# A change to a kernel

A Trainium2 kernel in raw Bass for eight cores. Each change is traced through the code before it is run; then its result is given, and at the end why.

## The inputs

From the reference program:

~~~python
D_MODEL = 2048
BATCH = 4
SEQ = 2048
DEPTH = 4
N_A_LAYERS = DEPTH // 2
N_B_LAYERS = DEPTH - N_A_LAYERS
CHUNK = 128
A_GROUPS = 8
A_HALF = D_MODEL
HEAD_DIM = 64
N_HEADS = D_MODEL // HEAD_DIM
N_KV_HEADS = N_HEADS // 8
WINDOW = 128
BLOCK = WINDOW
N_BUCKETS = 32
MAX_DISTANCE = 128
D_FF = ((8 * D_MODEL // 3 + 255) // 256) * 256
RMS_EPS = 1e-5
NEG_INF = -1e30
kernel_name = "yoco_gmlp_swa_sink_hybrid"
def setup_inputs(seed: int = 0) -> dict:
    key = jax.random.key(seed)
    ks = jax.random.split(key, 24)
    f32 = jnp.float32
    out_scale = (2.0 * DEPTH) ** -0.5
    def nrm(k, shape, scale):
        return jax.random.normal(k, shape, f32) * scale
    kv_dim = 2 * N_KV_HEADS * HEAD_DIM
    return {
        "x": nrm(ks[0], (BATCH, SEQ, D_MODEL), 1.0),
        "mix_norm": 1.0 + nrm(ks[1], (DEPTH, D_MODEL), 0.1),
        "ffn_norm": 1.0 + nrm(ks[2], (DEPTH, D_MODEL), 0.1),
        "a_w_in": nrm(ks[3], (N_A_LAYERS, D_MODEL, 2 * A_HALF), D_MODEL ** -0.5),
        "a_norm_v": 1.0 + nrm(ks[4], (N_A_LAYERS, A_HALF), 0.1),
        "a_w_s": nrm(ks[5], (N_A_LAYERS, A_GROUPS, CHUNK, CHUNK), CHUNK ** -0.5),
        "a_b_s": 1.0 + nrm(ks[6], (N_A_LAYERS, A_GROUPS, CHUNK), 0.1),
        "a_w_out": nrm(ks[7], (N_A_LAYERS, A_HALF, D_MODEL), A_HALF ** -0.5 * out_scale),
        "kv_norm": 1.0 + nrm(ks[8], (D_MODEL,), 0.1),
        "w_kv": nrm(ks[9], (D_MODEL, kv_dim), D_MODEL ** -0.5),
        "b_kv": nrm(ks[10], (kv_dim,), 0.02),
        "b_w_q": nrm(ks[11], (N_B_LAYERS, D_MODEL, N_HEADS * HEAD_DIM), D_MODEL ** -0.5),
        "b_b_q": nrm(ks[12], (N_B_LAYERS, N_HEADS * HEAD_DIM), 0.02),
        "b_sinks": nrm(ks[13], (N_B_LAYERS, N_HEADS), 1.0),
        "b_w_o": nrm(ks[14], (N_B_LAYERS, N_HEADS * HEAD_DIM, D_MODEL), (N_HEADS * HEAD_DIM) ** -0.5 * out_scale),
        "b_b_o": nrm(ks[15], (N_B_LAYERS, D_MODEL), 0.02),
        "rel_bias": nrm(ks[16], (N_BUCKETS, N_HEADS), 0.5),
        "ffn_w_gate": nrm(ks[17], (DEPTH, D_MODEL, D_FF), D_MODEL ** -0.5),
        "ffn_w_up": nrm(ks[18], (DEPTH, D_MODEL, D_FF), D_MODEL ** -0.5),
        "ffn_w_down": nrm(ks[19], (DEPTH, D_FF, D_MODEL), D_FF ** -0.5 * out_scale),
        "final_norm": 1.0 + nrm(ks[20], (D_MODEL,), 0.1),
    }
~~~

## The kernel

This version passes the check below. Parts that the changes do not touch are left out, as marked.

~~~python
import math
from collections import deque
from contextlib import ExitStack
import numpy as np
import concourse.bass as bass
import concourse.mybir as mybir
from concourse.bass_utils import run_bass_kernel_spmd
F32 = mybir.dt.float32
BF16 = mybir.dt.bfloat16
AF = mybir.ActivationFunctionType
ALU = mybir.AluOpType
AX = mybir.AxisListType
D = 2048
KC = 16
DFF = 5632
NSC = 11
EPS = 1e-5
NMAIN = 1024
NHALO = 128
NSLOT = 4
MASKV = -30000.0
C_MIX = 0
C_FFN = 64
C_KV = 128
C_FIN = 144
C_NV = 160
C_BQ = 192
C_BO = 224
C_BK = 256
NCOL = 260
class Grp:
    def __init__(self, kind, t0, n):
        self.kind, self.t0, self.n = kind, t0, n
        self.a0 = t0 if kind == "h" else NHALO + t0
        self.tiles = [self.a0 // 128 + i for i in range(n // 128)]
        self.key = (kind, t0)
G01 = [Grp("h", 0, 128), Grp("m", 0, 512), Grp("m", 512, 512)]
G23 = [Grp("m", 0, 512), Grp("m", 512, 512)]
class Plan:
    ENG = ("pe", "act", "dve", "pool", "sp")
    def __init__(self, nc, stack):
        self.nc, self.stack = nc, stack
        self.sems = []
        self.lists = {e: [] for e in self.ENG}
        self.waited = {e: {} for e in self.ENG}
        self.cnt = {}
        self.esem = {}
        for e in self.ENG:
            self.esem[e] = self.new_sem("s_" + e)
            self.cnt[e] = 0
    def new_sem(self, name):
        s = self.stack.enter_context(self.nc.semaphore(name))
        self.sems.append(s)
        return len(self.sems) - 1
    def wait(self, eng, tok):
        if tok is None:
            return
        si, val = tok
        if eng == "pe" and si == self.esem["pe"]:
            return
        if self.waited[eng].get(si, 0) >= val:
            return
        self.waited[eng][si] = val
        self.lists[eng].append(("w", si, val))
    def op(self, eng, fn, deps=(), ms=True, inc=None):
        for d in deps:
            if isinstance(d, list):
                for dd in d:
                    self.wait(eng, dd)
            else:
                self.wait(eng, d)
        if inc is not None:
            self.lists[eng].append(("o", fn, inc[0], inc[1]))
            return None
        if ms:
            self.cnt[eng] += 1
            self.lists[eng].append(("o", fn, self.esem[eng], 1))
            return (self.esem[eng], self.cnt[eng])
        self.lists[eng].append(("o", fn, None, 0))
        return None
    def last(self, eng):
        return (self.esem[eng], self.cnt[eng]) if self.cnt[eng] else None
    def fence(self):
        return [self.last("pe"), self.last("act"), self.last("dve")]
    def replay(self, eng, e):
        for it in self.lists[eng]:
            if it[0] == "w":
                e.wait_ge(self.sems[it[1]], it[2])
            else:
                ins = it[1](e)
                if it[2] is not None:
                    ins.then_inc(self.sems[it[2]], it[3])
class Pool:
    def __init__(self, aps):
        self.aps = aps
        self.free = [None] * len(aps)
        self.nxt = 0
    def get(self):
        i = self.nxt
        self.nxt = (i + 1) % len(self.aps)
        return i, self.aps[i], self.free[i]
    def rel(self, i, tok):
        self.free[i] = tok
def build():
    nc = bass.Bass("TRN2", target_bir_lowering=False)
    def dram(name, shape, kind="ExternalInput"):
        return nc.dram_tensor(name, list(shape), F32, kind=kind).ap()
# ... lines 108 to 125 left out
    with ExitStack() as st:
        pl = Plan(nc, st)
        def sb(name, shape, dt):
            return st.enter_context(nc.sbuf_tensor(name, list(shape), dt))
# ... lines 130 to 134 left out
        cols = sb("cols_sb", [128, NCOL], F32)
# ... lines 136 to 139 left out
        A = sb("arenaA", [128, 18432], BF16)
        Bq = sb("arenaB", [128, 4608], BF16)
        Vt = sb("Vt", [128, 9, 260], BF16)
        T = sb("arenaT", [128, 6144], BF16)
        ps = st.enter_context(nc.psum_tensor("ps", [128, 8, 512], F32))
        ident_f = cst[:, 0:128]
        triu = cst[:, 128:256]
        def psf(b):
            return ps[:, b, :]
        def psb(b):
            return ps[:, b, :].bitcast(BF16)
        def f32view(t, off, n):
            return t[:, off:off + n].bitcast(F32)
        tbuf = [f32view(T, i * 1024, 1024) for i in range(6)]
# ... lines 154 to 156 left out
        class Banks:
            def __init__(self, ids):
                self.ids, self.nxt = ids, 0
            def get(self):
                for _ in range(len(self.ids)):
                    b = self.ids[self.nxt]
                    self.nxt = (self.nxt + 1) % len(self.ids)
                    if not banks_pending[b]:
                        banks_pending[b] = True
                        return b, banks_free[b]
                raise AssertionError("no free PSUM bank in pool")
            @staticmethod
            def rel(b, tok):
                banks_free[b] = tok
                banks_pending[b] = False
        banks = Banks(list(range(8)))
        sp_sems = [pl.new_sem(f"sp{i}") for i in range(8)]
        sp_n = [0]
        def sp_dma(out_ap, in_ap, deps=()):
            i = sp_n[0]
            sp_n[0] += 1
            si = sp_sems[i % 8]
            k = i // 8
            prev = (si, 16 * k) if k > 0 else None
            pl.op("sp", lambda e: e.dma_start(out=out_ap, in_=in_ap), deps=[prev] + list(deps), inc=(si, 16))
            return (si, 16 * (k + 1))
# ... lines 183 to 185 left out
        ring_nxt = [0]
        def ring_load(dmas, after=()):
            s = ring_nxt[0]
            ring_nxt[0] = (s + 1) % NSLOT
            t = ring_t[s]
            for dst_fn, src in dmas:
                dst = dst_fn(t)
                pl.op("pool", lambda e, dst=dst, src=src: e.dma_start(out=dst, in_=src),
                      deps=[ring_free[s], *after], inc=(ring_sem[s], 16))
                ring_fills[s] += 1
            return s, t, (ring_sem[s], 16 * ring_fills[s])
        def ring_rel(s, tok):
            ring_free[s] = tok
        def block(w, c0):
            return [(lambda t: t[:, :], w[c0 // 256])]
        def cview(t):
            return t[:, :].rearrange("p (k c) -> p k c", k=KC)
        def rview(t):
            return t[:, :].rearrange("p (j n) -> p j n", j=2)
        def hT(kc, g):
            return (hT_h if g.kind == "h" else hT_m)[:, kc, g.t0:g.t0 + g.n]
        def xnT(kc, g):
            return (xn_h if g.kind == "h" else xn_m)[:, kc, g.t0:g.t0 + g.n]
        def xn_tile(kc, t):
            return xn_h[:, kc, :] if t == 0 else xn_m[:, kc, (t - 1) * 128:t * 128]
        h_tok = {}
        xn_tok = {}
        scales = deque()
        t_ones = pl.op("dve", lambda e: e.memset(ones_b[:, :], 1.0 / D))
        epsc = small[:, 90:91]
        t_eps = pl.op("dve", lambda e: e.memset(epsc, EPS))
        def load_x(g, k0, nk, after=()):
            base = hT_h if g.kind == "h" else hT_m
            t_ld = sp_dma(base[:, k0:k0 + nk, g.t0:g.t0 + g.n], xin[:, k0:k0 + nk, g.a0:g.a0 + g.n], after)
            for kc in range(k0, k0 + nk):
                h_tok[(g.key, kc)] = t_ld
            return t_ld
        first_w = {}
        def load_w(cb, after):
            sl, tl, ld = ring_load(block(win_d[0], D + cb * 256), after)
            first_w[cb] = (sl, cview(tl), ld)
        load_x(G01[0], 0, KC)
        t_cols = sp_dma(cols[:, :], cols_d[:, :])
        load_w(0, [])
        x0 = [load_x(G01[1], k0, 4) for k0 in range(0, KC, 4)]
# ... lines 231 to 233 left out
        load_w(3, [x1[3]])
        t_x = x1[3]
        t_cst = sp_dma(cst[:, :], cst_d[:, :], [t_x])
        bq8 = sb("bq8", [128, 32], F32)
        t_bq8 = pl.op("dve", lambda e: e.tensor_scalar(out=bq8[:, :], in0=cols[:, C_BQ:C_BQ + 32], scalar1=0.125, scalar2=None,
                                                     op0=ALU.mult), deps=[t_cols])
        sums = {}
        sq_pend = deque()
        def norm_sq(g, kc):
            qi, sq, sqf = sqpool.get()
            t_sq = pl.op("act", lambda e: e.activation(out=sq[:, :g.n], in_=hT(kc, g), func=AF.Square),
                         deps=[sqf, h_tok[(g.key, kc)]])
            sq_pend.append((g, qi, sq, t_sq))
        def norm_mm(keep):
            while len(sq_pend) > keep:
                g, qi, sq, t_sq = sq_pend.popleft()
                if g.key not in sums:
                    b, bf = banks.get()
                    sums[g.key] = {"bank": b, "bf": bf, "n": 0}
                c = sums[g.key]
                t_mm = pl.op("pe", lambda e, g=g, sq=sq, b=c["bank"], k=c["n"]: e.matmul(
                    psf(b)[:, :g.n], lhsT=ones_b[:, :], rhs=sq[:, :g.n], start=(k == 0), stop=(k == KC - 1)),
                    deps=[t_sq, c["bf"], t_ones])
                c["n"] += 1
                c["t_mm"] = t_mm
                sqpool.rel(qi, t_mm)
        def norm_rs(g):
            c = sums[g.key]
            assert c["n"] == KC
            acc = psf(c["bank"])[:, :g.n]
            t_l = pl.op("act", lambda e: e.activation(out=acc, in_=acc, func=AF.Ln, bias=epsc, scale=1.0),
                        deps=[c["t_mm"], t_eps])
            c["t_rs"] = pl.op("act", lambda e: e.activation(out=acc, in_=acc, func=AF.Exp, scale=-0.5), deps=[t_l])
        def norm_scale(g, cbase, keep=False):
            c = sums[g.key]
            xn_tok.pop(g.key, None)
            def one(kc):
                t_x = pl.op("dve", lambda e: e.scalar_tensor_tensor(
                    out=xnT(kc, g), in0=hT(kc, g), scalar=cols[:, cbase + kc:cbase + kc + 1],
                    in1=psf(c["bank"])[:, :g.n], op0=ALU.mult, op1=ALU.mult),
                    deps=[c["t_rs"], t_cols, h_tok[(g.key, kc)], c.get("xn_free")])
                if kc == KC - 1:
                    xn_tok[g.key] = t_x
                    if not keep:
                        banks.rel(c["bank"], t_x)
                        del sums[g.key]
            for kc in range(KC):
                scales.append(lambda kc=kc: one(kc))
        def drip(n):
            for _ in range(min(n, len(scales))):
                scales.popleft()()
        def need_xn(g):
            while g.key not in xn_tok:
                scales.popleft()()
        half_tok = {}
        t_idb = []
        def norm_scale_halves(g, cbase):
            c = sums[g.key]
            base_h, base_x = (hT_h, xn_h) if g.kind == "h" else (hT_m, xn_m)
            width = min(256, g.n)
            def one(kc, c0):
                t_x = pl.op("dve", lambda e: e.scalar_tensor_tensor(
                    out=base_x[:, kc, g.t0 + c0:g.t0 + c0 + width], in0=base_h[:, kc, g.t0 + c0:g.t0 + c0 + width],
                    scalar=cols[:, cbase + kc:cbase + kc + 1], in1=psf(c["bank"])[:, c0:c0 + width],
                    op0=ALU.mult, op1=ALU.mult), deps=[c["t_rs"], t_cols, h_tok[(g.key, kc)]])
                if kc == KC - 1:
                    half_tok[(g.key, c0)] = t_x
                    if c0 + width == g.n:
                        xn_tok[g.key] = t_x
                        banks.rel(c["bank"], t_x)
                        del sums[g.key]
            for c0 in range(0, g.n, width):
                for kc in range(KC):
                    scales.append(lambda kc=kc, c0=c0: one(kc, c0))
        def need_tile(t):
            g = G01[0 if t == 0 else 1 if t <= 4 else 2]
            part = (g.key, 256 * ((t - g.tiles[0]) // 2))
            while g.key not in xn_tok and part not in half_tok:
                scales.popleft()()
            return half_tok.get(part, xn_tok.get(g.key))
        def accum(b, g, dc, t_mm, bias_col=None):
            n = g.n
            if bias_col is None:
                tok = pl.op("dve", lambda e: e.tensor_tensor(out=hT(dc, g), in0=psf(b)[:, :n], in1=hT(dc, g), op=ALU.add),
                            deps=[t_mm])
            else:
                tok = pl.op("dve", lambda e: e.scalar_tensor_tensor(
                    out=hT(dc, g), in0=psf(b)[:, :n], scalar=bias_col, in1=hT(dc, g), op0=ALU.add, op1=ALU.add),
                    deps=[t_mm])
            banks.rel(b, tok)
            h_tok[(g.key, dc)] = tok
            return tok
        class Project:
            def __init__(self, view_of, groups, mm, bias_of, norm):
                self.view_of, self.groups, self.mm = view_of, groups, mm
                self.bias_of, self.norm = bias_of, norm
                self.slots = {}
            def load(self, cbk):
                sl, tl, ld = ring_load(block(self.view_of, cbk * 256))
                self.slots[cbk] = (sl, cview(tl), ld)
            def tile(self, cbk, j, g, blocks):
                sl, wo, ld = self.slots[cbk]
                dc = cbk * 2 + j
                b, bf = banks.get()
                tmm = None
                for kc in range(KC):
                    tmm = pl.op("pe", self.mm(wo, kc, j, g, b), deps=[ld, blocks, bf], ms=(kc == KC - 1))
                accum(b, g, dc, tmm, self.bias_of(dc))
                norm_sq(g, dc)
                norm_mm(2)
                if j == 1 and g is self.groups[-1]:
                    ring_rel(sl, tmm)
            def first(self, g, blocks):
                return [lambda c=c, j=j: self.tile(c, j, g, blocks) for c in range(2) for j in range(2)]
            def rest(self, blocks):
                for cbk in range(2, 6):
                    self.load(cbk)
                    for j in range(2):
                        for g in self.groups:
                            self.tile(cbk, j, g, blocks)
                self.load(6)
                self.load(7)
                prev = None
                for g in self.groups:
                    for n, (cbk, j) in enumerate(((6, 0), (6, 1), (7, 0), (7, 1))):
                        self.tile(cbk, j, g, blocks)
                        if prev is not None and n == 0:
                            norm_mm(1)
                            norm_rs(prev)
                            norm_scale(prev, self.norm)
                        drip(5)
                    prev = g
                norm_mm(0)
                norm_rs(prev)
                norm_scale(prev, self.norm)
        def phase_ffn(l, groups, after):
            ntok = NHALO + NMAIN
            hid = [A[:, i * 4 * ntok:(i + 1) * 4 * ntok].rearrange("p (j n) -> p j n", j=4) for i in range(2)]
            sgp = Pool([f32view(A, 2 * 4 * ntok + i * 1024, 1024) for i in range(3)])
            hid_tok = [None, None]
            fen = pl.fence()
            def GU(s):
                hb = hid[s % 2]
                last = None
                for half in range(2):
                    c0 = s * 512 + half * 256
                    sg_, tg_, lg = ring_load(block(wg_d[l], c0))
                    su_, tu_, lu = ring_load(block(wu_d[l], c0))
                    wg, wu = cview(tg_), cview(tu_)
                    tU = None
                    first = s == 0 and half == 0
                    for j, g in ([(j, g) for g in groups for j in range(2)] if first else
                                 [(j, g) for j in range(2) for g in groups]):
                            jj = half * 2 + j
                            need_xn(g)
                            n = g.n
                            bg, fg = banks.get()
                            bu, fu = banks.get()
                            for kc in range(KC):
                                tG = pl.op("pe", lambda e, kc=kc, g=g, bg=bg, j=j, wg=wg: e.matmul(
                                    psf(bg)[:, :g.n], lhsT=wg[:, kc, j * 128:(j + 1) * 128], rhs=xnT(kc, g),
                                    start=(kc == 0), stop=(kc == KC - 1)),
                                    deps=[lg, xn_tok[g.key], fg], ms=(kc == KC - 1))
                            for kc in range(KC):
                                tU = pl.op("pe", lambda e, kc=kc, g=g, bu=bu, j=j, wu=wu: e.matmul(
                                    psf(bu)[:, :g.n], lhsT=wu[:, kc, j * 128:(j + 1) * 128], rhs=xnT(kc, g),
                                    start=(kc == 0), stop=(kc == KC - 1)),
                                    deps=[lu, fu], ms=(kc == KC - 1))
                            si, sgt, sf = sgp.get()
                            t1 = pl.op("act", lambda e, sgt=sgt, bg=bg, n=n: e.activation(
                                out=sgt[:, :n], in_=psf(bg)[:, :n], func=AF.Silu), deps=[tG, sf, fen])
                            banks.rel(bg, t1)
                            t2 = pl.op("dve", lambda e, sgt=sgt, bu=bu, n=n, jj=jj, g=g: e.tensor_tensor(
                                out=hb[:, jj, g.a0:g.a0 + n], in0=psf(bu)[:, :n], in1=sgt[:, :n], op=ALU.mult),
                                deps=[tU, t1, fen])
                            banks.rel(bu, t2)
                            sgp.rel(si, t2)
                            last = t2
                            if first:
                                drip(8)
                    ring_rel(sg_, tU)
                    ring_rel(su_, tU)
                hid_tok[s % 2] = last
            def down(parts, dc, g):
                b, bf = banks.get()
                tmm = None
                for k, (w, ld, s, jj) in enumerate(parts):
                    tmm = pl.op("pe", lambda e, k=k, w=w, s=s, jj=jj: e.matmul(
                        psf(b)[:, :g.n], lhsT=w, rhs=hid[s % 2][:, jj, g.a0:g.a0 + g.n],
                        start=(k == 0), stop=(k == len(parts) - 1)),
                        deps=[ld, hid_tok[s % 2], bf], ms=(k == len(parts) - 1))
                accum(b, g, dc, tmm)
                return tmm
            def DOWN(s):
                slots = [ring_load(block(wd_d[l], s * 512 + k * 256)) for k in range(2)]
                tmm = None
                for dc in range(KC):
                    for g in groups:
                        tmm = down([(rview(slots[jj // 2][1])[:, jj % 2, dc * 128:(dc + 1) * 128], slots[jj // 2][2], s, jj)
                                    for jj in range(4)], dc, g)
                for sl, _, _ in slots:
                    ring_rel(sl, tmm)
            def DOWN_last():
                slots = [ring_load(block(wd_d[l], (2 * NSC - 4 + c) * 256)) for c in range(4)]
                def tile(dc, g):
                    _, tl, ld = slots[dc // 4]
                    wd = tl[:, :].rearrange("p (j n) -> p j n", j=8)
                    tmm = down([(wd[:, k, (dc % 4) * 128:(dc % 4 + 1) * 128], ld, NSC - 2 + k // 4, k % 4)
                                for k in range(8)], dc, g)
                    norm_sq(g, dc)
                    return tmm
                early, last = groups[:-1], groups[-1]
                for dc in range(KC):
                    for g in early:
                        tile(dc, g)
                        norm_mm(2)
                for dc in range(KC):
                    tmm = tile(dc, last)
                    norm_mm(1 if dc < len(early) else 2)
                    if dc % 4 == 3:
                        ring_rel(slots[dc // 4][0], tmm)
                    if dc < len(early):
                        norm_rs(early[dc])
                        after(early[dc])
                    if dc > 0:
                        drip(2 if dc < 9 and len(early) > 1 else 1)
                norm_mm(0)
                norm_rs(last)
                after(last)
            GU(0)
            for s in range(NSC):
                if s + 1 < NSC:
                    GU(s + 1)
                if s < NSC - 2:
                    DOWN(s)
            DOWN_last()
        def phase_gmlp(l):
            i = l
            groups = G01
            fen = pl.fence()
            v = A[:, :].rearrange("p (t d) -> p t d", t=9)
            ntok = NHALO + NMAIN
            ubuf = [f32view(T, 0, 4 * ntok).rearrange("p (j n) -> p j n", j=2),
                    f32view(Bq, 0, 4 * ntok).rearrange("p (j n) -> p j n", j=2)]
            gtp = Pool([f32view(T, 4 * ntok + k * 512, 512) for k in range(3)])
            VtF = Vt[:, :, :].rearrange("p a b -> p (a b)")
            WsT = VtF[:, 0:1024].rearrange("p (g t) -> p g t", g=8)
            bbp = Pool([VtF[:, 1024:1280].bitcast(F32), VtF[:, 1280:1536].bitcast(F32)])
            junk = VtF[:, 1536:1792]
            ssv = small[:, 0:72].rearrange("p (t c) -> p t c", t=9)
            ss9 = small[:, 72:81]
            rsv = small[:, 81:90]
            ws_ld = []
            for hh in range(2):
                tb = tbuf[2 + hh]
                ws_ld.append(sp_dma(tb[:, :].rearrange("p (g t) -> p g t", g=4), wst_d[i, :, hh * 4:(hh + 1) * 4, :],
                                    deps=[fen]))
            def spatial_weights():
                tok = None
                for hh in range(2):
                    for gg in range(4):
                        tok = pl.op("dve", lambda e, gg=gg, hh=hh: e.tensor_tensor(
                            out=WsT[:, hh * 4 + gg, :], in0=tbuf[2 + hh][:, gg * 128:(gg + 1) * 128], in1=triu, op=ALU.mult),
                            deps=[ws_ld[hh], t_cst, fen])
                return tok
            head = 3 if l == 0 else 2
            parts = (G01[0].tiles + G01[1].tiles, G01[2].tiles)
            unitsA = [(cb, t) for part in parts for cb in range(head) for t in part]
            unitsA += [(cb, t) for cb in range(head, 8) for t in range(9)]
            stA = {}
            slotA = dict(first_w) if l == 0 else {}
            junk_tok = [None]
            vn_tok = {}
            def A1(u):
# ... lines 508 to 512 left out
                t_xn = need_tile(t)
                b, bf = banks.get()
                tmm = None
                for kc in range(KC):
# ... lines 517 to 519 left out
                if t == 8:
                    ring_rel(sl, tmm)
                t_v = pl.op("act", lambda e: e.activation(out=v[:, t, cb * 256:(cb + 1) * 256], in_=psf(b)[:, :256],
                                                          func=AF.Gelu_apprx_tanh), deps=[tmm, fen])
                banks.rel(b, t_v)
                stA[u] = t_v
                if cb < head:
                    drip(4)
            def A2(u):
                cb, t = u
                t_v = stA.pop(u)
                junk_tok[0] = pl.op("act", lambda e: e.activation(
                    out=junk, in_=v[:, t, cb * 256:(cb + 1) * 256], func=AF.Square,
                    accum_out=ssv[:, t, cb:cb + 1]), deps=[t_v, junk_tok[0], fen])
            for k in range(len(unitsA) + 1):
                if k < len(unitsA):
                    A1(unitsA[k])
                if k > 0:
                    A2(unitsA[k - 1])
                if l == 0 and 6 <= k < 10:
                    g = G01[2]
                    for kc in range(4 * (k - 6), 4 * (k - 5)):
                        norm_sq(g, kc)
                        norm_mm(2 if kc < KC - 1 else 0)
                    if k == 9:
                        norm_rs(g)
                        norm_scale_halves(g, C_MIX)
                if k == 40:
                    t_ws = spatial_weights()
                    half_tok.clear()
                    if l == 0:
                        t_idb.append(pl.op("dve", lambda e: e.tensor_copy(out=ident_b[:, :], in_=ident_f), deps=[t_cst]))
            t_a = pl.op("dve", lambda e: e.tensor_reduce(out=ss9, in_=ssv, axis=AX.X, op=ALU.add), deps=[junk_tok[0]])
            t_b = pl.op("dve", lambda e: e.tensor_scalar(out=ss9, in0=ss9, scalar1=1.0 / D, scalar2=EPS,
                                                       op0=ALU.mult, op1=ALU.add), deps=[t_a])
            t_c0 = pl.op("act", lambda e: e.activation(out=rsv, in_=ss9, func=AF.Sqrt), deps=[t_b])
            t_c = pl.op("dve", lambda e: e.reciprocal(out=rsv, in_=rsv), deps=[t_c0])
            for t in range(9):
                vn_tok[t] = pl.op("dve", lambda e, t=t: e.tensor_scalar(
                    out=v[:, t, :], in0=v[:, t, :], scalar1=rsv[:, t:t + 1], scalar2=None, op0=ALU.mult), deps=[t_c])
            u_slot, u_tok, bb_slot = {}, {}, {}
            u_free = [None, None]
            gate_tok = {}
            tilesU = [(g8, j, g) for g8 in range(8) for j in range(2) for g in groups]
            def U_mm(g8, j, g):
                if j == 0 and g is groups[0]:
                    sl, tl, ld = ring_load(block(win_d[i], g8 * 256))
                    u_slot[g8] = (sl, cview(tl), ld)
# ... lines 568 to 570 left out
                n = g.n
                b, bf = banks.get()
                tmm = None
                for kc in range(KC):
                    tmm = pl.op("pe", lambda e, kc=kc: e.matmul(
                        psf(b)[:, :n], lhsT=wu[:, kc, j * 128:(j + 1) * 128], rhs=xnT(kc, g),
                        start=(kc == 0), stop=(kc == KC - 1)), deps=[ld, bf], ms=(kc == KC - 1))
                if j == 1 and g is groups[-1]:
                    ring_rel(sl, tmm)
                t_u = pl.op("act", lambda e: e.activation(out=ubuf[g8 % 2][:, j, g.a0:g.a0 + n], in_=psf(b)[:, :n],
                                                          func=AF.Gelu_apprx_tanh), deps=[tmm, t_ws, u_free[g8 % 2]])
                banks.rel(b, t_u)
                u_tok[(g8, j, g.a0)] = t_u
            def S_mm(g8, j, g):
                dcg = 2 * g8 + j
                n = g.n
                bi, bb, t_bb = bb_slot[g8]
                b, bf = banks.get()
                tmm = None
                for ti, t in enumerate(g.tiles):
                    tmm = pl.op("pe", lambda e, ti=ti, t=t: e.matmul(
                        psf(b)[:, ti * 128:(ti + 1) * 128], lhsT=v[:, t, dcg * 128:(dcg + 1) * 128],
                        rhs=WsT[:, g8, :], start=True, stop=True),
                        deps=[vn_tok[t], t_ws, bf], ms=(ti == len(g.tiles) - 1))
                last = None
                for c0 in range(0, n, 256):
# ... lines 597 to 626 left out
            def out_mm(wo, kc, j, g, b):
                nt, t0_ = g.n // 128, g.tiles[0]
                return lambda e: e.matmul(
                    psf(b)[:, :g.n].rearrange("p (a t) -> p a t", a=nt), lhsT=wo[:, kc, j * 128:(j + 1) * 128],
                    rhs=v[:, t0_:t0_ + nt, kc * 128:(kc + 1) * 128], start=(kc == 0), stop=(kc == KC - 1))
# ... lines 632 to 638 left out
        KT = Bq[:, :].rearrange("p (m n) -> p m n", m=4)
        Vo = Vt[:, :, :].rearrange("p t (h d) -> p t h d", h=4)
        def phase_kv():
            groups = G01
            fen = pl.fence()
            bv = tbuf[3][:, 0:256]
            pl.op("dve", lambda e: e.memset(Vo[:, :, :, 64:65], 1.0), deps=[fen])
            t_bv = sp_dma(bv, bkv_d[256:512].partition_broadcast(128), deps=[fen])
            slk, tlk, ldk = ring_load(block(wkv_d, 0))
            slv, tlv, ldv = ring_load(block(wkv_d, 256))
            wk, wv = cview(tlk), cview(tlv)
            tmk = tmv = None
            for g in groups:
                need_xn(g)
                for m in range(2):
                    b, bf = banks.get()
                    for kc in range(KC):
                        tmk = pl.op("pe", lambda e, kc=kc, g=g, b=b, m=m: e.matmul(
                            psf(b)[:, :g.n], lhsT=wk[:, kc, m * 128:(m + 1) * 128], rhs=xnT(kc, g),
                            start=(kc == 0), stop=(kc == KC - 1)), deps=[ldk, xn_tok[g.key], bf], ms=(kc == KC - 1))
                    t_e = None
                    for hh in range(2):
                        kvh = 2 * m + hh
                        for half in range(2):
                            t_e = pl.op("act", lambda e, g=g, b=b, kvh=kvh, hh=hh, half=half: e.activation(
                                out=KT[half * 64:half * 64 + 64, kvh, g.a0:g.a0 + g.n], in_=psf(b)[hh * 64:hh * 64 + 64, :g.n],
                                func=AF.Identity, bias=cols[hh * 64:hh * 64 + 64, C_BK + kvh:C_BK + kvh + 1], scale=1.0),
                                deps=[tmk, t_cols, fen])
                    banks.rel(b, t_e)
                for t in g.tiles:
                    b, bf = banks.get()
                    for kc in range(KC):
                        tmv = pl.op("pe", lambda e, kc=kc, t=t, b=b: e.matmul(
                            psf(b)[:, :256], lhsT=xn_tile(kc, t), rhs=wv[:, kc, :], start=(kc == 0), stop=(kc == KC - 1)),
                            deps=[ldv, bf], ms=(kc == KC - 1))
                    t_e = pl.op("dve", lambda e, t=t, b=b: e.tensor_tensor(
                        out=Vo[:, t, :, 0:64], in0=psf(b)[:, :256].rearrange("p (h d) -> p h d", h=4),
                        in1=bv.rearrange("p (h d) -> p h d", h=4), op=ALU.add),
                                deps=[tmv, t_bv, fen])
                    banks.rel(b, t_e)
                    drip(4)
                if g.kind == "m":
                    sums[g.key]["xn_free"] = tmv
                    norm_scale(g, C_MIX + 32)
                else:
                    banks.rel(sums[g.key]["bank"], xn_tok[g.key])
                    del sums[g.key]
            ring_rel(slk, tmk)
            ring_rel(slv, tmv)
        bias_sem = [pl.new_sem(f"bias{k}") for k in range(3)]
        n_bias = [0, 0, 0]
        def bias_load(k, dst, src, deps):
            pl.op("pool", lambda e: e.dma_start(out=dst, in_=src), deps=deps, inc=(bias_sem[k], 16))
            n_bias[k] += 1
            return (bias_sem[k], 16 * n_bias[k])
        def phase_attn(l):
# ... lines 695 to 717 left out
            def load_q(quad):
                sl, tl, ld = ring_load(block(wq_d[i], quad * 256))
                wq[quad] = (sl, cview(tl), ld)
            def q_tile(quad, a, g, pool):
                gi = groups.index(g)
                key = (quad % 2, gi)
# ... lines 724 to 748 left out
            def load_bias(quad):
                bias_tok[quad] = bias_load(quad % 2, biasb[quad % 2], biasg_d[:, quad, :].rearrange("p (e c) -> p e c", e=2),
                                           [fen, q_read.get((quad - 2, 1))])
            def load_bias0(quad):
                bias0["tok"] = bias_load(2, biasb[2], bias0_d[:, quad, :].rearrange("p (e c) -> p e c", e=2),
                                         [fen, bias0.get("read")])
# ... lines 755 to 795 left out
            def exponentials(it):
# ... lines 797 to 801 left out
                for x in range(4):
                    t_e = pl.op("act", lambda e, x=x: e.activation(
                        out=p[:, x, :], in_=sc[:, x, :], func=AF.Exp, bias=negm[:, x:x + 1], scale=1.0),
                        deps=[t2, pf, fen], ms=(x == 3))
                banks_free[b0] = banks_free[b0 + 1] = t_e
                t_d = pl.op("act", lambda e: e.activation(out=dd, in_=dd, func=AF.Exp), deps=[t3])
                c.update(pi=pi, p=p, tE=t_e, tD=t_d)
            def transposes(it):
                c = stt[it]
                b, bf = poolT.get()
                tmm = None
                for x in range(4):
                    for kb in range(2):
                        tmm = pl.op("pe", lambda e, x=x, kb=kb: e.transpose(
                            out=psb(b)[:, (2 * x + kb) * 128:(2 * x + kb + 1) * 128],
                            in_=c["p"][:, x, kb * 128:(kb + 1) * 128], identity=ident_b[:, :]),
                            deps=[c["tE"], bf], ms=(x == 3 and kb == 1))
                pp.rel(c["pi"], tmm)
                c["bT"], c["tT"] = b, tmm
            def probs(it):
                c = stt[it]
                b = c["bT"]
                c["ti"], c["pT"], tf = pTp.get()
                c["tPT"] = pl.op("dve", lambda e: e.tensor_copy(
                    out=c["pT"], in_=psb(b).rearrange("p (x b q) -> p x b q", x=4, b=2)), deps=[c["tT"], tf, fen])
                Banks.rel(b, c["tPT"])
            def values(it):
                quad, qb = it
# ... lines 830 to 833 left out
                for x in range(4):
                    for kb in range(2):
                        tmm = pl.op("pe", lambda e, x=x, kb=kb: e.matmul(
                            psf(b)[:, x * 65:(x + 1) * 65], lhsT=c["pT"][:, x, kb, :],
                            rhs=Vo[:, qb + kb, kvh, :], start=(kb == 0), stop=(kb == 1)),
                            deps=[c["tPT"], bf, fen], ms=(x == 3 and kb == 1))
                pTp.rel(c["ti"], tmm)
                o4 = psf(b)[:, 0:260].rearrange("p (x d) -> p x d", x=4)
                t6 = pl.op("dve", lambda e: e.tensor_tensor(out=c["den"].unsqueeze(2), in0=o4[:, :, 64:65],
                                                          in1=c["dd"].unsqueeze(2), op=ALU.add), deps=[tmm, c["tD"]])
                t7 = pl.op("dve", lambda e: e.reciprocal(out=c["rden"], in_=c["den"]), deps=[t6])
                oi, o, of = op_.get()
                t_o = pl.op("dve", lambda e: e.tensor_tensor(
                    out=o.rearrange("p (a e d) -> p e a d", a=2, e=2), in0=o4[:, :, 0:64].rearrange("p (e a) d -> p e a d", e=2),
                    in1=c["rden"].rearrange("p (e a) -> p e a", e=2).unsqueeze(3).broadcast_to([128, 2, 2, 64]),
                    op=ALU.mult), deps=[t7, of, fen])
                Banks.rel(b, t_o)
                smp.rel(c["mi"], t_o)
                c.update(oi=oi, o=o, t_o=t_o)
            def outputs(it):
# ... lines 854 to 857 left out
                for a in range(2):
                    tmm = pl.op("pe", lambda e, a=a: e.transpose(
                        out=psb(b)[:, a * 128:(a + 1) * 128], in_=c["o"][:, a * 128:(a + 1) * 128], identity=ident_b[:, :]),
                        deps=[c["t_o"], bf], ms=(a == 1))
                op_.rel(c["oi"], tmm)
                t_a = pl.op("act", lambda e: e.activation(
                    out=attnT[:, 2 * quad:2 * quad + 2, qb * 128:(qb + 1) * 128],
                    in_=psb(b)[:, 0:256].rearrange("p (a q) -> p a q", a=2), func=AF.Copy), deps=[tmm, fen])
                Banks.rel(b, t_a)
                attn_tok[qb // 4] = t_a
            load_q(0)
# ... lines 869 to 873 left out
            load_q(3)
            need_xn(groups[0])
            for quad in range(2):
                for a in range(2):
                    for mm in q_tile(quad, a, groups[0], banks):
                        mm()
                    drip(4)
            need_xn(groups[1])
            def o_mm(wo, kc, j, g, b):
                return lambda e: e.matmul(
                    psf(b)[:, :g.n], lhsT=wo[:, kc, j * 128:(j + 1) * 128], rhs=attnT[:, kc, g.t0:g.t0 + g.n],
                    start=(kc == 0), stop=(kc == KC - 1))
            pj = Project(wo_d[i], groups, o_mm, lambda dc: cols[:, C_BO + 16 * i + dc:C_BO + 16 * i + dc + 1], C_FFN + 16 * l)
            order = [(0, 1), (1, 1)] + [(quad, gi) for quad in range(2, 8) for gi in range(2)]
            tiles = [(quad, a, groups[gi]) for quad, gi in order for a in range(2)]
            fill = deque()
            for k, (quad, a, g) in enumerate(tiles):
                mms = {}
                def chunk(k0, k1, quad=quad, a=a, g=g, mms=mms):
                    if k0 == 0:
                        mms["l"] = q_tile(quad, a, g, poolQ)
                    for mm in mms["l"][k0:k1]:
                        mm()
                cuts = (0, 6, 11, 16) if k % 7 == 6 else (0, 8, 16)
                fill.extend([(lambda k0, k1, chunk=chunk, lo=lo, hi=hi: chunk(lo + k0, min(lo + k1, hi)), hi - lo)
                             for lo, hi in zip(cuts, cuts[1:])])
            its = [(quad, qb) for quad in range(8) for qb in range(8)]
            n = len(its)
            first = []
            for step in range(n + 4):
                if 3 <= step < n + 3:
                    probs(its[step - 3])
                if step < n:
                    scores(its[step])
                    maxima(its[step])
                if step >= 4:
                    outputs(its[step - 4])
                part, count = fill.popleft() if fill else (None, 0)
                if part:
                    part(0, 3)
                if 3 <= step < n + 3:
                    values(its[step - 3])
                if part:
                    part(3, count)
                if step == n:
                    for k in range(4):
                        sqpool.rel(k, q_read[(7, 1)])
                    banks.ids, banks.nxt = [7, 0, 1, 2, 3], 0
                    first = pj.first(groups[0], attn_tok[0])
                if step >= n:
                    first.pop(0)()
                if 2 <= step < n + 2:
                    transposes(its[step - 2])
                if step < n:
                    exponentials(its[step])
            banks.ids, banks.nxt = list(range(8)), 0
            for tile in pj.first(groups[1], attn_tok[1]):
                tile()
            pj.rest(attn_tok[1])
        st_sem = pl.new_sem("st")
        n_st = [0]
        def final_scale(g):
            c = sums.pop(g.key)
            t_x = None
            for kc in range(KC):
                t_x = pl.op("dve", lambda e, kc=kc: e.scalar_tensor_tensor(
                    out=hT(kc, g), in0=hT(kc, g), scalar=cols[:, C_FIN + kc:C_FIN + kc + 1],
                    in1=psf(c["bank"])[:, :g.n], op0=ALU.mult, op1=ALU.mult),
                    deps=[c["t_rs"], t_cols, h_tok[(g.key, kc)]])
                if kc % 4 == 3:
                    pl.op("sp", lambda e, k0=kc - 3: e.dma_start(
                        out=out[:, k0:k0 + 4, g.t0:g.t0 + g.n], in_=hT_m[:, k0:k0 + 4, g.t0:g.t0 + g.n]),
                        deps=[t_x], inc=(st_sem, 16))
                    n_st[0] += 1
            banks.rel(c["bank"], t_x)
        def after_ffn(l):
            if l == 3:
                return final_scale
            return lambda g: norm_scale(g, C_KV if l == 1 else C_MIX + 16 * (l + 1), keep=(l == 1))
        for g in G01[:2]:
            for kc in range(KC):
                norm_sq(g, kc)
                norm_mm(2)
            norm_mm(0)
            norm_rs(g)
            norm_scale_halves(g, C_MIX)
        for l in range(4):
            if l < 2:
                phase_gmlp(l)
            else:
                if l == 2:
                    phase_kv()
                phase_attn(l)
            phase_ffn(l, G01 if l < 2 else G23, after_ffn(l))
        pl.wait("sp", (st_sem, 16 * n_st[0]))
        with nc.Block() as block:
            @block.tensor
            def _(e):
                pl.replay("pe", e)
            @block.scalar
            def _(e):
                pl.replay("act", e)
            @block.vector
            def _(e):
                pl.replay("dve", e)
            @block.gpsimd
            def _(e):
                pl.replay("pool", e)
            @block.sync
            def _(e):
                pl.replay("sp", e)
    return nc
def _colblocks(w):
    w = np.asarray(w, np.float32)
    w = w.reshape(w.shape[:-2] + (KC, 128, w.shape[-1] // 256, 256))
    n = w.ndim
    return np.ascontiguousarray(np.moveaxis(w, n - 2, n - 4).swapaxes(n - 3, n - 2)).reshape(w.shape[:-4] + (-1, 128, 4096))
def _rowblocks(w):
    w = np.asarray(w, np.float32)
    w = w.reshape(w.shape[:-2] + (w.shape[-2] // 256, 2, 128, w.shape[-1]))
    n = w.ndim
    return np.ascontiguousarray(w.swapaxes(n - 3, n - 2)).reshape(w.shape[:-4] + (-1, 128, 4096))
def _colize(v):
    return np.ascontiguousarray(np.asarray(v, np.float32).reshape(-1, 128).T)
def _t5_bucket(dist):
    max_exact = 16
    d = np.maximum(dist, 1).astype(np.float32)
    large = max_exact + (np.log(d / np.float32(max_exact)) / np.float32(math.log(128 / max_exact))
                         * np.float32(32 - max_exact)).astype(np.int32)
    large = np.minimum(large, 31)
    return np.where(dist < max_exact, dist, large)
def _host_tables(inp):
    cols = np.zeros((128, NCOL), np.float32)
    for l in range(4):
        cols[:, C_MIX + 16 * l:C_MIX + 16 * (l + 1)] = _colize(inp["mix_norm"][l])
        cols[:, C_FFN + 16 * l:C_FFN + 16 * (l + 1)] = _colize(inp["ffn_norm"][l])
    cols[:, C_KV:C_KV + 16] = _colize(inp["kv_norm"])
    cols[:, C_FIN:C_FIN + 16] = _colize(inp["final_norm"])
    for i in range(2):
        cols[:, C_NV + 16 * i:C_NV + 16 * (i + 1)] = _colize(inp["a_norm_v"][i])
        cols[:, C_BQ + 16 * i:C_BQ + 16 * (i + 1)] = _colize(inp["b_b_q"][i])
        cols[:, C_BO + 16 * i:C_BO + 16 * (i + 1)] = _colize(inp["b_b_o"][i])
    bk = np.asarray(inp["b_kv"], np.float32)[:256].reshape(4, 64)
    cols[:, C_BK:C_BK + 4] = np.concatenate([bk, bk], axis=1).T
    cst = np.zeros((128, 256), np.float32)
    cst[:, 0:128] = np.eye(128, dtype=np.float32)
# ... lines 1020 to 1025 left out
    bucket = _t5_bucket(np.clip(dist, 0, None).astype(np.int32))
    rel = np.concatenate([np.asarray(inp["rel_bias"], np.float32), np.full((1, 32), MASKV, np.float32)], axis=0)
    def table(mask):
        rows = rel[np.where(mask, bucket, 32)].reshape(128, 256, 8, 2, 2)
        return np.ascontiguousarray(rows.transpose(0, 2, 4, 3, 1).reshape(128, 8, 1024))
    return cols, cst, table(first), table(in_window)
def _core_x(x, c):
    b, half = c // 2, c % 2
    xm = x[b, half * NMAIN:(half + 1) * NMAIN]
    if half == 0:
        halo = np.zeros((NHALO, D), np.float32)
    else:
        halo = x[b, NMAIN - NHALO:NMAIN]
    xt = np.concatenate([halo, xm], axis=0).T.reshape(KC, 128, NHALO + NMAIN)
    return np.ascontiguousarray(xt.transpose(1, 0, 2))
_NC_CACHE = {}
def _get_nc():
    if "nc" not in _NC_CACHE:
        _NC_CACHE["nc"] = build()
    return _NC_CACHE["nc"]
def _in_map(inp, tabs, c):
    cols, cst, bias_first, biasg = tabs
    m = {"xin": _core_x(inp["x"], c), "cols": cols, "cst": cst, "biasg": biasg,
         "bias0": bias_first if c % 2 == 0 else biasg, "a_w_sT": inp["_a_w_sT"], "b_sinks": inp["_b_sinks"]}
    for name in ("ffn_w_gate", "ffn_w_up", "ffn_w_down", "a_w_in", "a_b_s", "a_w_out", "w_kv", "b_kv", "b_w_q", "b_w_o"):
        m[name] = inp[name]
    return m
# ... lines 1053 to 1072 left out
~~~

## The check

Each version is built for the chip and then run in the instruction-level simulator with its race detector on. The run must end, and the outputs must be finite and agree with the reference within bounds. A version can fail by a data race, a semaphore race, a deadlock, NaN or inf, wrong values, a read of memory that it has not written, or a refusal by the build. The simulator fills memory that was never written with NaN and refuses most reads of bytes that still belong to an earlier tile.

## Change 1, to the kernel above

~~~diff
--- before.py
+++ after.py
@@ -346,16 +346,16 @@
             def first(self, g, blocks):
                 return [lambda c=c, j=j: self.tile(c, j, g, blocks) for c in range(2) for j in range(2)]
             def rest(self, blocks):
-                for cbk in range(2, 6):
+                for cbk in range(2, 5):
                     self.load(cbk)
                     for j in range(2):
                         for g in self.groups:
                             self.tile(cbk, j, g, blocks)
-                self.load(6)
-                self.load(7)
+                for cbk in range(5, 8):
+                    self.load(cbk)
                 prev = None
                 for g in self.groups:
-                    for n, (cbk, j) in enumerate(((6, 0), (6, 1), (7, 0), (7, 1))):
+                    for n, (cbk, j) in enumerate((cbk, j) for cbk in range(5, 8) for j in range(2)):
                         self.tile(cbk, j, g, blocks)
                         if prev is not None and n == 0:
                             norm_mm(1)
@@ -442,24 +442,25 @@
                                 for k in range(8)], dc, g)
                     norm_sq(g, dc)
                     return tmm
-                early, last = groups[:-1], groups[-1]
-                for dc in range(KC):
-                    for g in early:
-                        tile(dc, g)
-                        norm_mm(2)
-                for dc in range(KC):
-                    tmm = tile(dc, last)
-                    norm_mm(1 if dc < len(early) else 2)
-                    if dc % 4 == 3:
-                        ring_rel(slots[dc // 4][0], tmm)
-                    if dc < len(early):
-                        norm_rs(early[dc])
-                        after(early[dc])
-                    if dc > 0:
-                        drip(2 if dc < 9 and len(early) > 1 else 1)
+                waves = [groups[:-1], groups[-1:]] if l < 3 else [groups[:1], [Grp("m", 512, 256)], [Grp("m", 768, 256)]]
+                done = []
+                for wave in waves:
+                    final = wave is waves[-1]
+                    for dc in range(KC):
+                        for g in wave:
+                            tmm = tile(dc, g)
+                        norm_mm(1 if dc < len(done) else 2)
+                        if final and dc % 4 == 3:
+                            ring_rel(slots[dc // 4][0], tmm)
+                        if dc < len(done):
+                            norm_rs(done[dc])
+                            after(done[dc])
+                        if dc > 0:
+                            drip(2 if dc < 9 and len(done) > 1 else 1)
+                    done = wave
                 norm_mm(0)
-                norm_rs(last)
-                after(last)
+                norm_rs(done[0])
+                after(done[0])
             GU(0)
             for s in range(NSC):
                 if s + 1 < NSC:
@@ -932,20 +933,37 @@
             pj.rest(attn_tok[1])
         st_sem = pl.new_sem("st")
         n_st = [0]
+        n_copy = [0]
+        copy_free = [None, None]
         def final_scale(g):
             c = sums.pop(g.key)
-            t_x = None
-            for kc in range(KC):
-                t_x = pl.op("dve", lambda e, kc=kc: e.scalar_tensor_tensor(
-                    out=hT(kc, g), in0=hT(kc, g), scalar=cols[:, C_FIN + kc:C_FIN + kc + 1],
-                    in1=psf(c["bank"])[:, :g.n], op0=ALU.mult, op1=ALU.mult),
-                    deps=[c["t_rs"], t_cols, h_tok[(g.key, kc)]])
+            copy = tbuf[2 + n_copy[0] % 2][:, :g.n]
+            t_copy = pl.op("act", lambda e: e.activation(out=copy, in_=psf(c["bank"])[:, :g.n], func=AF.Copy),
+                           deps=[c["t_rs"], copy_free[n_copy[0] % 2]])
+            slot = n_copy[0] % 2
+            n_copy[0] += 1
+            made = {}
+            def one(kc):
+                col = cols[:, C_FIN + kc:C_FIN + kc + 1]
+                if kc % 8 in (1, 4, 6):
+                    t_w = pl.op("act", lambda e: e.activation(out=hT(kc, g), in_=hT(kc, g), func=AF.Copy, scale=col),
+                                deps=[t_cols, h_tok[(g.key, kc)]])
+                    made[kc] = pl.op("pool", lambda e: e.tensor_tensor(out=hT(kc, g), in0=hT(kc, g), in1=copy, op=ALU.mult),
+                                     deps=[t_copy, t_w])
+                    copy_free[slot] = made[kc]
+                else:
+                    made[kc] = pl.op("dve", lambda e: e.scalar_tensor_tensor(
+                        out=hT(kc, g), in0=hT(kc, g), scalar=col, in1=psf(c["bank"])[:, :g.n], op0=ALU.mult, op1=ALU.mult),
+                        deps=[t_copy, t_cols, h_tok[(g.key, kc)]])
                 if kc % 4 == 3:
                     pl.op("sp", lambda e, k0=kc - 3: e.dma_start(
                         out=out[:, k0:k0 + 4, g.t0:g.t0 + g.n], in_=hT_m[:, k0:k0 + 4, g.t0:g.t0 + g.n]),
-                        deps=[t_x], inc=(st_sem, 16))
+                        deps=[made[k] for k in range(kc - 3, kc + 1)], inc=(st_sem, 16))
                     n_st[0] += 1
-            banks.rel(c["bank"], t_x)
+                if kc == KC - 1:
+                    banks.rel(c["bank"], made[kc])
+            for kc in range(KC):
+                scales.append(lambda kc=kc: one(kc))
         def after_ffn(l):
             if l == 3:
                 return final_scale
@@ -965,6 +983,7 @@
                     phase_kv()
                 phase_attn(l)
             phase_ffn(l, G01 if l < 2 else G23, after_ffn(l))
+        drip(len(scales))
         pl.wait("sp", (st_sem, 16 * n_st[0]))
         with nc.Block() as block:
             @block.tensor
~~~

### Trace

1. The hunks.
   - `Project.rest`: the sequential blocks become 2..4. Blocks 5, 6 and 7 are loaded together (three ring slots) and run group by group, six tiles per group.
   - `DOWN_last`: wave lists replace `early`/`last`. For l = 3 the second group splits into `Grp("m", 512, 256)` and `Grp("m", 768, 256)`. It touches `sqpool`, PSUM banks, `sums`, `h_tok` and the ring slots.
   - `final_scale`: ACT copies the rs bank to `tbuf[2]`/`tbuf[3]`. Columns kc%8 in (1,4,6) go through ACT and then Pool, the rest through DVE. The work is queued on `scales`. `copy_free`, `made` and `st_sem` are involved.
   - A `drip(len(scales))` is added before the final SP wait.

2. Ring in `rest`. `ring_load` takes `ring_free[s]` as it stands at trace time, so an unreleased slot would be overwritten. Is any slot still held? In attention, `first(groups[1])` releases blocks 0 and 1 at j == 1. Blocks 2, 3 and 4 are each released by their last tile before the next load. Blocks 5, 6, 7 then take three of `NSLOT = 4` slots, all released. Each of them is released on `j == 1 and g is self.groups[-1]`, before `GU(0)` loads. The gMLP caller is left out, but loads 2..4 already cycle the ring the same way, so three further loads add no wrap over a live slot.

3. Counts in `rest`. `norm_rs(prev)` asserts `c["n"] == KC`. Tiles per group are 4 from `first`, 6 from blocks 2..4 and 6 from blocks 5..7, giving dc 0..15. At n == 0 of the next group, `norm_mm(1)` keeps only the new group's Square, so all 16 sums of `prev` are in. Six tiles at `drip(5)` exceed the 16 scales, and they write xn, while the projections read `attnT` or `v`. The earlier xn readers are on PE, and `t_rs` waits for a later PE matmul. This agrees.

4. Square buffers in `DOWN_last`. With wave 0 of two groups (l < 2), `norm_mm(2)` now runs after both tiles. Pending goes 2, 3, 4 where it formerly peaked at 3. Does the fourth get reuse a live buffer? The pool definition is left out, but `for k in range(4): sqpool.rel(k, ...)` indexes `free[3]`, so there are at least four buffers. With two kept, the next two round-robin slots have already been released with their `t_mm`. Steady state at dc = 7: two held, two taken, then the oldest two popped and released. No stale token is used.

5. Wave edge for l < 2. After dc = 15, two Squares remain, one per early group. In wave 1 at dc = 0, tile(last) makes three, and `norm_mm(1)` pops both. `norm_rs(done[0])` sees n == 16, and at dc = 1 `done[1]` follows. For l = 2, `done` has one member and both leftovers are its dc 14 and 15. The final `norm_mm(0); norm_rs(done[0])` has `done = wave`, the last single group. Slots are released only under `final`, as all waves need them.

6. l = 3 keys. `Grp("m", 512, 256).key` equals the old ("m", 512). Could an old `sums` entry survive? `norm_scale` deletes it at kc = 15, and `need_xn` in `GU(0)` forces that. `h_tok[(("m",768), dc)]` is set by `accum` before `norm_sq` reads it. The hid slice for 768 is 896:1152, inside ntok = 1152. Columns 512:768 and 768:1024 are disjoint and together cover the old group. `hid_tok` covers both halves. The earlier DVE write to the same hT columns in `DOWN(8)` lies at least 16 tiles back. PE's wait on the eight-bank rotation's DVE tokens precedes the `t_mm` that the new add waits for.

7. Queue of scales, by hand. Wave 1 dc = 0 calls `final_scale(g0)` and queues 16. dc 1..15 drip one each (kc 0..14). Wave 2 dc = 0 queues g512's 16; dc = 1 runs g0 kc = 15, and dc 2..15 run g512 kc 0..13. After the loop g768 is queued, leaving 2 + 16 = 18. The new `drip(len(scales))` emits them before `pl.wait("sp", (st_sem, 16 * n_st[0]))`. Stores: 3 groups × 4 = 12, wait 192. The total counts every store, so shared increments cannot satisfy it early.

8. Copy buffers. Who else owns T columns 2048..4095? FFN uses A only. `sqpool` placement is not printed. However, at l = 0 the weights DMA'd to `tbuf[2]`/`tbuf[3]` stay live until k == 40, while `norm_sq` runs at k 6..9, so an overlap would have broken the passing version. Attention's users of T precede the ffn `fen`, on which ACT and DVE wait in GU, and bias loads were consumed by engines under that fence. Both indexes are taken before `n_copy[0] += 1`. Slots go 0, 1, 0. The third copy waits `copy_free[0]`, which is g0's Pool result for kc = 14, emitted in wave 1. Pool's count at that value includes its earlier reads. Width 512 f32 fits one tbuf.

9. PSUM bank of rs. ACT's copy waits `t_rs` (only PE skips its own waits). DVE's reads wait `t_copy`, so ACT and DVE never read the bank together. The Trainium skill's PSUM page says two engines in one bank and quadrant collide even on reads, and this wait prevents it. The bank returns with `made[15]`. 15 % 8 = 7 is a DVE op and the last DVE read, so PE cannot enter early.

10. Split columns. kc = 1: ACT writes hT in place after `t_cols` and `h_tok`. The older Square read of those bytes is behind `t_mm`, on which Ln waited earlier in the ACT list. Pool waits `t_copy, t_w`, and all its operands are SBUF fp32, so the PSUM ban on GpSimd is kept. Its semaphore is `s_pool`, a compute increment of 1, separate from the ring semaphores. The ScalarE page allows a [128,1] scale operand, and the default bias with Copy needs nothing new. Stores wait on all four entries of `made`: for kc = 7 these are 4 (Pool), 5 (DVE), 6 (Pool), 7 (DVE).

11. Deadlock and late binding. Every dependency is a token from an op emitted earlier, so the trace order is itself a valid schedule. Pool's new multiplies come after the last ring loads. `one(kc)` binds kc, col, copy and slot locally, and the store binds `k0` by default argument. The result is (h·col)·rs, as before up to rounding.

12. Weighing. No fault followed from any hunk. The riskiest new access is Pool's multiply from the `tbuf` copy with in-place hT, closed by `deps=[t_copy, t_w]` and, for reuse, `copy_free[slot] = made[kc]`. Residual doubt rests on the unseen `sqpool` placement and the builder's view of Copy with a column scale. The forecast is that the version passes.

Verdict before the run: it passes the check (chance of passing: 88 in 100).

### Result

The version passed the check. It also gave the right result on a Trainium2 chip.

## Why change 1 passed

A near version was refused by the build:

~~~text
ValueError: I-50485: Engine Pool is invalid for TensorScalarPtr instruction. Must be DVE. A scalar_tensor_tensor runs only on the Vector engine (DVE), and the compiler refuses the program. Use nc.vector.scalar_tensor_tensor
  line 997, in build: @block.gpsimd
  line 999, in _: pl.replay("pool", e)
  line 90, in replay: ins = it[1](e)
  line 949, in <lambda>: made[kc] = pl.op("pool", lambda e: e.scalar_tensor_tensor(
~~~

From that version to this one:

~~~diff
--- before.py
+++ after.py
@@ -947,7 +947,8 @@
                 col = cols[:, C_FIN + kc:C_FIN + kc + 1]
                 if kc % 8 in (1, 4, 6):
-                    made[kc] = pl.op("pool", lambda e: e.scalar_tensor_tensor(
-                        out=hT(kc, g), in0=hT(kc, g), scalar=col, in1=copy, op0=ALU.mult, op1=ALU.mult),
-                        deps=[t_copy, t_cols, h_tok[(g.key, kc)]])
+                    t_w = pl.op("act", lambda e: e.activation(out=hT(kc, g), in_=hT(kc, g), func=AF.Copy, scale=col),
+                                deps=[t_cols, h_tok[(g.key, kc)]])
+                    made[kc] = pl.op("pool", lambda e: e.tensor_tensor(out=hT(kc, g), in0=hT(kc, g), in1=copy, op=ALU.mult),
+                                     deps=[t_copy, t_w])
                     copy_free[slot] = made[kc]
                 else:
~~~

In this change, the Pool share of the final scaling could break most easily, because only some instructions exist on that engine. The rule comes from the message: a `scalar_tensor_tensor` runs only on DVE. The near version issued that form through `"pool"` with `scalar=col` and `in1=copy`, and the build refused it at `made[kc] = pl.op("pool", lambda e: e.scalar_tensor_tensor(`.

This version splits the product. ACT multiplies by the column with `func=AF.Copy, scale=col`. Pool then runs `e.tensor_tensor(out=hT(kc, g), in0=hT(kc, g), in1=copy, op=ALU.mult)`, a two-tensor form that the skill's GPSIMD page describes as running there. Both inputs lie in SBUF, since `copy` is a view of `tbuf`, so the page's ban on PSUM for GpSimd is kept.

The split adds a hand-over between engines on the same bytes. `deps=[t_copy, t_w]` orders it, and the store waits for all four `made` tokens. `copy_free[slot] = made[kc]` guards the first copy buffer until the third group reuses it. What dropping those waits would do is not run.

The trace in hindsight. The forecast was right. Step 10 decided it, closing the ACT to Pool hand-over by `t_copy, t_w` and the PSUM ban by SBUF operands. It did not ask whether Pool has the instruction form at all, which is the fault the near version shows; the GPSIMD page would have closed that.

The recount agrees: 4 + 6 + 6 tiles per group, four pending Squares, 2 + 16 = 18 scales left, 12 stores for 192, and copy slots 0, 1, 0.

Steps 2, 4 and 8 lean on left-out lines, for the gMLP caller and the `sqpool` definition. The result settles both doubts that step 12 left open: the `sqpool` placement does no harm in this run, and the builder takes Copy with a column scale.

To carry over. When elementwise work moves from DVE to Pool, check first that the exact instruction form is allowed on Pool and that every operand is in SBUF. If the form must be split over two engines, then check the token that orders the two writes to the same bytes.
